# A change to a kernel

A Trainium2 kernel in Tile. Each change is traced through the code before it is run; then its result is given, and at the end why.

## The inputs

From the reference program:

~~~python
D_MODEL = 1024
BATCH = 1
SEQ = 1024
DEPTH = 2
GRID_W = 64
CTX_LEN = 256
N_HEADS_A = 4
DH_A = 64
DV_A = 2 * DH_A
WIDTH_A = N_HEADS_A * DV_A
N_HEADS_B = 4
DK_B = 64
DV_B = 64
WIDTH_BK = N_HEADS_B * DK_B
WIDTH_B = N_HEADS_B * DV_B
FN_GROUPS = 4
FN_GROUP_DIM = 64
WIDTH_C = FN_GROUPS * FN_GROUP_DIM
MIX_WIDTH = WIDTH_A + WIDTH_B + WIDTH_C
PROJ_SIZES = (WIDTH_A, WIDTH_A, WIDTH_A, WIDTH_BK, WIDTH_BK, WIDTH_BK, WIDTH_B, WIDTH_B, WIDTH_C)
PROJ_WIDTH = 3 * WIDTH_A + 3 * WIDTH_BK + 2 * WIDTH_B + WIDTH_C
D_FF = 2816
CONV_W = 3
Q_BLOCK = 128
CHUNK = 64
ROPE_BASE = 10000.0
EPS = 1e-6
kernel_name = 'hybrid_diffattn_hgrn2_fnet_convffn_dit'
_drawn_inputs = setup_inputs
def setup_inputs(seed: int = 0) -> dict:
    key = jax.random.key(seed)
    ks = jax.random.split(key, 20)
    f32 = jnp.float32
    def nrm(k, shape, s):
        return s * jax.random.normal(k, shape, f32)
    return {
        'x': nrm(ks[0], (BATCH, SEQ, D_MODEL), 1.0),
        'c': nrm(ks[1], (BATCH, D_MODEL), 1.0),
        'ctx': nrm(ks[2], (BATCH, CTX_LEN, D_MODEL), 1.0),
        'c_ctx': nrm(ks[3], (D_MODEL,), 1.0),
        'w_ada': nrm(ks[4], (DEPTH, D_MODEL, 6 * D_MODEL), 0.5 * D_MODEL ** -0.5),
        'b_ada': nrm(ks[5], (DEPTH, 6 * D_MODEL), 0.02),
        'norm1_w': 1.0 + nrm(ks[6], (DEPTH, D_MODEL), 0.05),
        'norm2_w': 1.0 + nrm(ks[7], (DEPTH, D_MODEL), 0.05),
        'w_in': nrm(ks[8], (DEPTH, D_MODEL, PROJ_WIDTH), D_MODEL ** -0.5),
        'lam_qk': nrm(ks[9], (DEPTH, 4, DH_A), 0.1),
        'subln_w': 1.0 + nrm(ks[10], (DEPTH, DV_A), 0.05),
        'lb_param': nrm(ks[11], (DEPTH, 2, WIDTH_BK), 0.5),
        'hgrn_norm_w': 1.0 + nrm(ks[12], (DEPTH, DV_B), 0.05),
        'w_fnet': nrm(ks[13], (DEPTH, WIDTH_C, WIDTH_C), WIDTH_C ** -0.5),
        'w_out': nrm(ks[14], (DEPTH, MIX_WIDTH, D_MODEL), MIX_WIDTH ** -0.5),
        'w_up': nrm(ks[15], (DEPTH, D_MODEL, 2 * D_FF), D_MODEL ** -0.5),
        'conv_w': jnp.array([0.0, 1.0, 0.0], f32)[None, :, None] + nrm(ks[16], (DEPTH, CONV_W, 2 * D_FF), 0.2),
        'conv_b': nrm(ks[17], (DEPTH, 2 * D_FF), 0.02),
        'w_down': nrm(ks[18], (DEPTH, D_FF, D_MODEL), D_FF ** -0.5),
        'final_norm_w': 1.0 + nrm(ks[19], (D_MODEL,), 0.05),
    }
def setup_inputs(seed=0):
    import zlib
    import numpy as np
    out = dict(_drawn_inputs(seed))
    spreads = {}
    factors = {'norm1_w': 2.907,
     'lam_qk': 8.0,
     'subln_w': 4.249,
     'hgrn_norm_w': 8.0,
     'conv_b': 6.539,
     'norm2_w': 4.65}
    for name, (base, spread) in spreads.items():
        noise = np.random.default_rng([zlib.crc32(name.encode()), seed]).standard_normal(out[name].shape)
        drawn = base * np.exp(spread * noise) if base else spread * noise
        out[name] = __import__('jax').numpy.asarray(drawn.astype(out[name].dtype))
    for name, factor in factors.items():
        out[name] = (out[name] * factor).astype(out[name].dtype)
    return out
~~~

## The kernel

This version passes the check below. Parts that the changes do not touch are left out, as marked.

~~~python
import math
from contextlib import ExitStack
import concourse.bass as bass
import concourse.tile as tile
from concourse import mybir
from concourse._compat import with_exitstack
F32 = mybir.dt.float32
F32R = mybir.dt.float32r
AF = mybir.ActivationFunctionType
ALU = mybir.AluOpType
AX = mybir.AxisListType
PSUM = bass.MemoryType.PSUM
P = 128
D = 1024
KD = D // P
CTX = 256
LAT = 1024
T = CTX + LAT
DEPTH = 2
NH = 4
DH = 64
CH = 64
NLEV = 7
SG = 256
EB, AHEAD, PC = 2, 1, 1
DFF = 2816
NF = DFF // P
EPS = 1e-6
LAT_CH = [(256, 512), (768, 512)]
CTX_CH = [(0, 256)]
SM = {}
_n = 0
for _l in range(DEPTH):
    for _name, _w in (("b_ada", 48), ("n1", 8), ("n2", 8), ("cw", 132), ("cb", 44), ("sub", 1), ("hg", 1), ("lb", 4)):
# ... lines 35 to 41 stand in the diff
    CST[_name] = (_n, _w)
    _n += _w
NCST = _n
ROPE_ORDER = [*range(0, 16), *range(32, 48), *range(16, 32), *range(48, 64)]
W_TILES = [*range(8), *range(12, 18), *range(20, 24)]
WT = {n: i for i, n in enumerate(W_TILES)}
def segs(chunks):
    return [(t0 + a, SG) for t0, n in chunks for a in range(0, n, SG)]
def cap(t, off, *dims):
# ... lines 51 to 57 stand in the diff
    cp = ctx.enter_context(tc.tile_pool(name="const", bufs=1))
    wp = ctx.enter_context(tc.tile_pool(name="w", bufs=3))
    dp = ctx.enter_context(tc.tile_pool(name="dram", bufs=1, space=bass.MemoryType.DRAM))
    cs = cp.tile([P, NCST], F32, name="cs")
    sm = cp.tile([P, NSM], F32, name="sm")
    DMA.dma_start(out=sm, in_=small)
    DMA.dma_start(out=cs, in_=cst)
    def C(name):
        o, w = CST[name]
        return cs[:, o:o + w]
    ident, ones, bdiag = C("id"), C("ones"), C("bd")
    eps_t = cp.tile([P, 1], F32, name="eps_t")
    V.memset(eps_t, EPS)
    one_t = cp.tile([P, 1], F32, name="one_t")
    V.memset(one_t, 1.0)
    vd = [dp.tile([3, T, 256], F32, name=f"vd{l}") for l in range(DEPTH)]
    pj = [dp.tile([NH, 2, P, T], F32, name=f"pj{l}") for l in range(DEPTH)]
    ud = [dp.tile([2, P, T], F32, name=f"ud{l}") for l in range(DEPTH)]
    mgd = [dp.tile([8, P, T], F32, name=f"mgd{l}") for l in range(DEPTH)]
    xsd = dp.tile([KD, P, T], F32, name="xsd")
    csd = dp.tile([2, D], F32, name="csd")
    mod = [[cp.tile([P, 48], F32, name=f"mod{l}_{s}") for s in range(2)] for l in range(DEPTH)]
    scl = [[cp.tile([P, 16], F32, name=f"scl{l}_{s}") for s in range(2)] for l in range(DEPTH)]
# ... lines 81 to 83 left out
    def mark(label):
        if dbg is not None:
            dbg(label)
    def modcol(l, s, part, k):
        return mod[l][s][:, part * 8 + k: part * 8 + k + 1]
    def load_w(src, n=1024):
        raw = wp.tile([P, 1024], F32, tag="wr", bufs=2, name="wr")
        DMA.dma_start(out=raw[:, :n], in_=src)
        hi = wp.tile([P, 1024], F32R, tag="wh", name="wh")
        S.copy(out=hi[:, :n], in_=raw[:, :n])
        lo = wp.tile([P, 1024], F32R, tag="wl", bufs=2, name="wl")
        G.tensor_tensor(out=lo[:, :n], in0=raw[:, :n], in1=hi[:, :n], op=ALU.subtract)
        return hi, lo
    def terms3(kw):
        first, second = [], []
        for w, c, h in kw:
            first += [(w[0][:, c:c + P], h[0]), (w[0][:, c:c + P], h[1])]
            second.append((w[1][:, c:c + P], h[0]))
        return first + second
    def ada_tiles(pool, l, s, tiles, cb, eng_of, bufs=2):
        for n in tiles:
            raw = pool.tile([P, D], F32, tag="adaw", bufs=bufs, name="adaw")
            DMA.dma_start(out=raw, in_=wada[l, n])
            for si in s:
                acc = mod[l][si][:, n:n + 1]
                junk = pool.tile([P, D], F32, tag="adaj", bufs=1, name="adaj")
                if eng_of() is V:
                    V.scalar_tensor_tensor(out=junk, in0=raw, scalar=1.0, in1=cb[si], op0=ALU.mult, op1=ALU.mult, accum_out=acc)
# ... lines 112 to 128 stand in the diff
            t = pool.tile([P, D], F32, tag=f"cb{s}", bufs=1, name="cb")
            DMA.dma_start(out=t, in_=csd[s].partition_broadcast(P))
            cb.append(t)
        return cb
# ... lines 133 to 174 stand in the diff
        last = l == DEPTH - 1
        lo = 256 if last else 0
        both = LAT_CH + CTX_CH
        qch = LAT_CH if last else both
        epool = tc.tile_pool(name=f"stage{l}", bufs=2, side="right")
        ep = epool.__enter__()
        with tc.tile_pool(name=f"psg{l}", bufs=3, space=PSUM) as psg:
            def gemm(nt, chunks, evac):
                w = load_w(win[l, nt])
                for t0, n in chunks:
                    ps = psg.tile([P, 512], F32, tag="g", name="g")
                    for i, (a, b) in enumerate(terms3([(w, k * P, hs[k]) for k in range(KD)])):
                        PE.matmul(ps[:, :n], lhsT=a, rhs=b[:, t0:t0 + n], start=(i == 0), stop=(i == 3 * KD - 1))
                    evac(ps[:, :n], t0, n)
            def gemm_v(j):
                ws = [load_w(winv[l, j, i]) for i in range(2)]
                terms = []
                for i, w in enumerate(ws):
                    for k in range(4):
                        for wi, hi in ((0, 0), (0, 1), (1, 0)):
                            terms.append((wi, hs[i * 4 + k][hi], w[wi][:, k * 256:(k + 1) * 256]))
                terms.sort(key=lambda x: x[0])
                for i in range(T // P):
                    ps = psg.tile([P, 512], F32, tag="g", name="gv")
                    for m, (_, a, b) in enumerate(terms):
                        PE.matmul(ps[:, :256], lhsT=a[:, i * P:(i + 1) * P], rhs=b, start=(m == 0), stop=(m == len(terms) - 1))
                    st = ep.tile([P, 512], F32, tag="st", name="st")
                    S.copy(out=st[:, :256], in_=ps[:, :256])
                    DMA.dma_start(out=vd[l][j, i * P:(i + 1) * P, :], in_=st[:, :256])
            def spill(dst):
                def f(ps, t0, n):
                    st = ep.tile([P, 512], F32, tag="st", name="st")
                    S.copy(out=st[:, :n], in_=ps)
                    DMA.dma_start(out=dst[:, t0:t0 + n], in_=st[:, :n])
# ... lines 209 to 212 left out
            with tc.tile_pool(name=f"psx{l}", bufs=5, space=PSUM) as psx:
                with tc.tile_pool(name=f"hgrn{l}", bufs=1, side="right") as gp:
                    mark("hgrn0")
                    hgrn_pair(l, 0, gp, psx, gemm, gemm_v, both, qch)
                    mark("fill0")
                    head(0)
                    head(1)
                    mark("hgrn1")
# ... lines 221 to 226 left out
                zpools = [tc.tile_pool(name=f"za{l}", bufs=1, side="right")]
                zps = [zpools[0].__enter__()]
                rpool = tc.tile_pool(name=f"rope{l}", bufs=2, side="right")
# ... lines 230 to 237 left out
                def late(h):
# ... lines 239 to 241 left out
                    for isq in range(2):
                        for t0, n in (qch if isq else CTX_CH + LAT_CH):
                            cs_ = slice(t0, t0 + n)
                            raw = rpp.tile([P, 512], F32, tag="raw", bufs=1, name="raw")
                            DMA.dma_start(out=raw[:, :n], in_=pj[l][h, isq, :, cs_])
                            if t0 >= CTX:
                                rp = rpp.tile([P, 2, 512], F32, tag="rp", bufs=1, name="rp")
                                DMA.dma_start(out=rp, in_=rope[:, :, t0 - CTX:t0 - CTX + n])
                                rot = rpp.tile([P, 512], F32, tag="rot", bufs=1, name="rot")
                                for b in range(4):
                                    DMA.dma_start(out=rot[b * 32:b * 32 + 32, :], in_=pj[l][h, isq, (b ^ 1) * 32:(b ^ 1) * 32 + 32, cs_])
                                V.tensor_tensor(out=raw, in0=raw, in1=rp[:, 0, :], op=ALU.mult)
                                G.tensor_tensor(out=rot, in0=rot, in1=rp[:, 1, :], op=ALU.mult)
                                V.tensor_tensor(out=raw, in0=raw, in1=rot, op=ALU.add)
                            hi = rpp.tile([P, 512], F32R, tag="hi", bufs=1, name="hi")
                            lw = rpp.tile([P, 512], F32R, tag="lw", bufs=1, name="lw")
                            scale = DH ** -0.5 if isq else 1.0
                            S.activation(out=hi[:, :n], in_=raw[:, :n], func=AF.Copy, scale=scale)
                            V.scalar_tensor_tensor(out=lw[:, :n], in0=raw[:, :n], scalar=scale, in1=hi[:, :n], op0=ALU.mult, op1=ALU.subtract)
                            for c in range(2):
                                r, ro = rows[c], rows[1 - c]
                                to = [(zq, r, hi), (zq, ro, hi), (zl, r, lw)] if isq else [(zk, r, hi), (zk, ro, lw)]
                                for z, rr, part in to:
                                    DMA.dma_start(out=z[rr, c, cs_].bitcast(F32), in_=part[r, :n].bitcast(F32))
                    return zk, zq, zl
                mark("fnet")
                with tc.tile_pool(name=f"fnet{l}", bufs=1, side="right") as fp:
                    fnet(l, fp, psx, not last)
                    mark("fill2")
                    ztiles(0)
                    zs = [late(0)]
                    head(3)
                    gemm_v(1)
                hpool.__exit__(None, None, None)
        zpools.append(tc.tile_pool(name=f"zb{l}", bufs=1, side="right"))
        zps.append(zpools[1].__enter__())
        ztiles(1)
        MA = (4, 5, 6)
        with tc.tile_pool(name=f"mga{l}", bufs=len(MA), side="left") as mga:
            with tc.tile_pool(name=f"att{l}", bufs=2, side="left") as ap, tc.tile_pool(name=f"psa{l}", bufs=2, space=PSUM) as pst:
                mark("att")
                attention(l, ap, zs, lambda h: zs.append(late(h)), pst)
                mark("mga")
                ms = load_merge(l, MA, mga, last)
            zpools[1].__exit__(None, None, None)
            rpool.__exit__(None, None, None)
            zpools[0].__exit__(None, None, None)
            epool.__exit__(None, None, None)
            xpool = tc.tile_pool(name=f"x{l + 1}", bufs=1, side="right")
            xp = xpool.__enter__()
# ... lines 292 to 304 stand in the diff
            mh = mgp.tile([P, T], F32R, tag="mh", name="mh")
            ml = mgp.tile([P, T], F32R, tag="ml", name="ml")
            for t0, n in LAT_CH + ([] if last else CTX_CH):
                raw = mgp.tile([P, 512], F32, tag="mraw", bufs=2, name="mraw")
                DMA.dma_start(out=raw[:, :n], in_=mgd[l][k, :, t0:t0 + n])
                S.copy(out=mh[:, t0:t0 + n], in_=raw[:, :n])
# ... lines 311 to 317 stand in the diff
            w = load_w(wout[l, d])
            for t0, n in LAT_CH + ([] if last else CTX_CH):
                ps = psg.tile([P, 512], F32, tag="g", name="g")
                for i, (a, b) in enumerate(terms3([(w, k * P, m) for k, m in ms])):
# ... lines 322 to 327 stand in the diff
        S.activation(out=w[:, :n], in_=w[:, :n], func=AF.Exp, scale=-1.0)
        S.activation(out=w[:, :n], in_=w[:, :n], func=AF.Ln, bias=one_t)
        g = gp.tile([P, 512], F32, tag="g", bufs=2, name="g")
        V.scalar_tensor_tensor(out=g[:, :n], in0=ps, scalar=0.0, in1=w[:, :n], op0=ALU.min, op1=ALU.subtract)
        if want_m:
            V.scalar_tensor_tensor(out=w[:, :n], in0=ps, scalar=0.0, in1=w[:, :n], op0=ALU.max, op1=ALU.add)
        return g, w
    def hgrn_pair(l, p, gp, psx, gemm, gemm_v, both, qch):
        last = l == DEPTH - 1
        NCK = T // CH
        kk = gp.tile([P, 2, T], F32, tag="kk", name="kk")
        uw = gp.tile([P, 2, T], F32, tag="uw", name="uw")
        tb = gp.tile([P, 2, NCK], F32, tag="tb", name="tb")
        q = gp.tile([P, T], F32, tag="q", name="q")
        vt = gp.tile([P, T // P, P], F32, tag="vt", name="vt")
        ds = gp.tile([P, 2, NCK, CH], F32, tag="ds", name="ds")
        def zev(d):
            def f(ps, t0, n):
                g, m = logsig(gp, ps, n, True)
                if last:
                    i = d * 2 + p
                    a, l1, l1a = (lbt[:, j, i:i + 1] for j in range(3))
                    S.activation(out=kk[:, d, t0:t0 + n], in_=m[:, :n], func=AF.Exp, scale=-1.0, bias=l1)
                    S.activation(out=m[:, :n], in_=g[:, :n], func=AF.Abs, bias=l1a)
                    S.activation(out=m[:, :n], in_=m[:, :n], func=AF.Exp, scale=-1.0)
                    S.activation(out=m[:, :n], in_=m[:, :n], func=AF.Ln, bias=one_t)
                    V.tensor_scalar(out=g[:, :n], in0=g[:, :n], scalar1=l1, scalar2=a, op0=ALU.add, op1=ALU.max)
                    V.tensor_tensor(out=g[:, :n], in0=g[:, :n], in1=m[:, :n], op=ALU.add)
                else:
                    S.activation(out=kk[:, d, t0:t0 + n], in_=m[:, :n], func=AF.Exp, scale=-1.0)
                V.tensor_tensor_scan(out=uw[:, d, t0:t0 + n], data0=C("rst")[:, :n], data1=g[:, :n], initial=0.0,
                                     op0=ALU.mult, op1=ALU.add)
                c0, nk = t0 // CH, n // CH
                V.tensor_copy(out=tb[:, d, c0:c0 + nk], in_=uw[:, d, t0:t0 + n].rearrange("p (c t) -> p c t", t=CH)[:, :, CH - 1])
                if d == 1:
                    V.tensor_tensor(out=uw[:, 1, t0:t0 + n], in0=uw[:, 1, t0:t0 + n], in1=g[:, :n], op=ALU.subtract)
            return f
        def qev(ps, t0, n):
            S.copy(out=q[:, t0:t0 + n], in_=ps)
        def gev(ps, t0, n):
            g, _ = logsig(gp, ps, n, False)
            S.activation(out=g[:, :n], in_=g[:, :n], func=AF.Exp)
            V.tensor_tensor(out=g[:, :n], in0=ps, in1=g[:, :n], op=ALU.mult)
            DMA.dma_start(out=mgd[l][4 + p, :, t0:t0 + n], in_=g[:, :n])
# ... lines 372 to 379 left out
        for t0, n in segs(both):
            g0, ng = t0 // P, n // P
            kt = gp.tile([P, 2, SG], F32, tag="A", bufs=2, name="kt")
# ... lines 383 to 409 left out
        S.activation(out=dec, in_=tb, func=AF.Exp)
# ... lines 411 to 416 left out
        before = [{orders[d][i]: orders[d][i - 1] for i in range(1, NCK)} for d in range(2)]
# ... lines 418 to 420 left out
        for t0, n in segs(qch):
            g0, ng, c0, nk = t0 // P, n // P, t0 // CH, n // CH
            e2 = gp.tile([P, 2, SG], F32, tag="A", bufs=2, name="e2")
# ... lines 424 to 434 left out
            for lev in range(NLEV):
                A = gp.tile([P, SG], F32, tag=f"LA{lev}", bufs=1, name="LA")
# ... lines 437 to 471 left out
            for g in range(ng):
                for j in range(2):
                    c = c0 + 2 * g + j
                    ops = psx.tile([P, CH], F32, tag="x", name="ops")
                    for h in range(2):
                        r = slice(h * 64, h * 64 + 64)
                        todo = [d for d in range(2) if c in before[d]]
# ... lines 479 to 485 left out
            sq = gp.tile([P, SG], F32, tag="sq", bufs=1, name="sq")
# ... lines 487 to 498 left out
    def fnet(l, fp, psx, with_ctx):
        wf = fp.tile([P, 2, 256], F32, name="wf")
        DMA.dma_start(out=wf, in_=wfn[l])
        cm = fp.tile([P, 2, 2, P], F32, name="cm")
        DMA.dma_start(out=cm, in_=chm)
        alt = fp.tile([P, 512], F32, name="alt")
        DMA.dma_start(out=alt, in_=dft[2, 0, :, 0, :])
        for t0, L, s in ranges(with_ctx):
# ... lines 507 to 513 left out
            for i in range(2):
# ... lines 515 to 524 left out
                for lt in range(0, nl, 2):
                    n2 = min(2, nl - lt)
# ... lines 527 to 562 left out
    def attention(l, ap, zs, more, pst):
        last = l == DEPTH - 1
# ... lines 565 to 609 left out
        def values(h, qt, nk, mx, es_):
# ... lines 611 to 614 left out
            if qt % 3 == PC:
                G.tensor_scalar(out=es_[1][:, :nk], in0=es_[1][:, :nk], scalar1=mx[:, 2:3], scalar2=None, op0=ALU.mult)
                G.tensor_tensor(out=es_[0][:, :nk], in0=es_[0][:, :nk], in1=es_[1][:, :nk], op=ALU.add)
            else:
                V.scalar_tensor_tensor(out=es_[0][:, :nk], in0=es_[1][:, :nk], scalar=mx[:, 2:3], in1=es_[0][:, :nk], op0=ALU.mult, op1=ALU.add)
            at = ap.tile([P, 10, P], F32, tag="at", name="at")
            for b in range(0, nk // P, 4):
                nb = min(4, nk // P - b)
                tp = pst.tile([P, 512], F32, tag="t", name="tp")
                for j in range(nb):
                    PE.transpose(tp[:, j * P:(j + 1) * P], es_[0][:, (b + j) * P:(b + j + 1) * P], ident)
                S.copy(out=at[:, b:b + nb, :], in_=tp[:, :nb * P].rearrange("p (j v) -> p j v", v=P))
            op = pst.tile([P, P], F32, tag="t", name="op")
            for j in range(nk // P):
                PE.matmul(op, lhsT=at[:, j, :], rhs=vt[:, j, :], start=(j == 0), stop=(j == nk // P - 1))
            V.tensor_copy(out=oh[:, qt, :], in_=op)
            jk = ap.tile([P, P], F32, tag="jk", name="jk")
            S.activation(out=jk, in_=op, func=AF.Square, accum_out=st[:, 2, qt:qt + 1])
# ... lines 633 to 637 left out
        def finish():
            h, qt, a = pend.pop(0)
            values(h, qt, *a)
            if qt == qts[-1]:
                post(h)
        for h, qt in work:
            if qt == qts[0]:
                mark(f"att{h}")
            pend.append((h, qt, scores(h, qt)))
            if h + 1 < NH and qt == qts[2]:
                prep(h + 1)
            if len(pend) > AHEAD:
                finish()
        while pend:
            finish()
    def gemm_t(psp, terms, with_ctx, evac):
        pl = psp.tile([P, 1024], F32, tag="gl", bufs=3, name="gl")
        nt = len(terms)
        for i, (t0, n) in enumerate(LAT_CH):
            for j, (a, b) in enumerate(terms):
                PE.matmul(pl[:, i * 512:i * 512 + n], lhsT=a, rhs=b[:, t0:t0 + n], start=(j == 0), stop=(j == nt - 1))
        pc = None
        if with_ctx:
            pc = psp.tile([P, 256], F32, tag="gc", bufs=2, name="gc")
            for j, (a, b) in enumerate(terms):
                PE.matmul(pc, lhsT=a, rhs=b[:, 0:256], start=(j == 0), stop=(j == nt - 1))
# ... lines 664 to 673 stand in the diff
                terms = terms3([(w, k * P, hs[k]) for k in range(KD)])
                cv = fp.tile([P, T], F32, tag="cv", bufs=3, name="cv")
                def tap(j):
                    return sm[:, cw + nt * 3 + j:cw + nt * 3 + j + 1]
                def ev(ps, t0, n, s):
                    S.activation(out=cv[:, t0:t0 + n], in_=ps, func=AF.Identity, scale=tap(1), bias=sm[:, cb + nt:cb + nt + 1])
                    V.scalar_tensor_tensor(out=cv[:, t0 + 1:t0 + n], in0=ps[:, 0:n - 1], scalar=tap(0), in1=cv[:, t0 + 1:t0 + n], op0=ALU.mult, op1=ALU.add)
                    V.scalar_tensor_tensor(out=cv[:, t0:t0 + n - 1], in0=ps[:, 1:n], scalar=tap(2), in1=cv[:, t0:t0 + n - 1], op0=ALU.mult, op1=ALU.add)
                gemm_t(psp, terms, not last, ev)
                return cv
            def up(f):
                g = conv(f)
                silu = S.activation(out=g[:, lo:], in_=g[:, lo:], func=AF.Silu)
                if f == NF - 1:
                    with tc.issue_after(silu.ins):
                        S.preload_act_table_set("natural_log_exp_and_others")
                v = conv(NF + f)
                V.tensor_tensor(out=v[:, lo:], in0=g[:, lo:], in1=v[:, lo:], op=ALU.mult)
                ah = fp.tile([P, T], F32R, tag="ah", bufs=PART + 1, name="ah")
                al = fp.tile([P, T], F32R, tag="al", bufs=PART + 1, name="al")
# ... lines 694 to 700 stand in the diff
                    def ev(ps, t0, n, s, d=d):
# ... lines 702 to 733 stand in the diff
        V.tensor_tensor(out=lt, in0=lq[:, :, 0:4:2, :], in1=lq[:, :, 1:4:2, :], op=ALU.mult)
        ls = pre.tile([P, DEPTH, 2], F32, tag="ls", name="ls")
        V.tensor_reduce(out=ls, in_=lt, axis=AX.X, op=ALU.add)
        S.activation(out=ls, in_=ls, func=AF.Exp)
        for l in range(DEPTH):
            li = 0.8 - 0.6 * math.exp(-0.3 * l)
            V.tensor_tensor(out=nlam[:, l:l + 1], in0=ls[:, l, 1:2], in1=ls[:, l, 0:1], op=ALU.subtract)
            V.tensor_scalar(out=nlam[:, l:l + 1], in0=nlam[:, l:l + 1], scalar1=-li, scalar2=None, op0=ALU.add)
            V.tensor_scalar(out=subw[:, l:l + 1], in0=sm[:, SM["sub", l]:SM["sub", l] + 1], scalar1=1.0 - li, scalar2=None, op0=ALU.mult)
        x0, x1 = (sm[:, SM["lb", i]:SM["lb", i] + 4] for i in range(2))
        lw = pre.tile([P, 3, 4], F32, tag="lw", name="lw")
        V.tensor_tensor(out=lw[:, 0, :], in0=x0, in1=x1, op=ALU.max)
        V.tensor_tensor(out=lw[:, 1, :], in0=x0, in1=lw[:, 0, :], op=ALU.subtract)
        V.tensor_tensor(out=lw[:, 2, :], in0=x1, in1=lw[:, 0, :], op=ALU.subtract)
        lx = pre.tile([P, 3, 4], F32, tag="lx", name="lx")
        S.activation(out=lx[:, 1:3, :], in_=lw[:, 1:3, :], func=AF.Exp)
        V.tensor_tensor(out=lx[:, 0, :], in0=lx[:, 1, :], in1=lx[:, 2, :], op=ALU.add)
        S.activation(out=lx[:, 0, :], in_=lx[:, 0, :], func=AF.Ln)
# ... lines 752 to 808 stand in the diff
    def put(name, a):
        o, w = CST[name]
        cst[:, o:o + w] = a
    put("id", np.eye(P))
    put("ones", 1.0)
    bd = np.kron(np.eye(2), np.ones((64, 64)))
    put("bd", bd)
    s = np.arange(P) % CH
    t = np.arange(CH)
    mk = np.zeros((P, NLEV, CH))
    for lev in range(NLEV - 1):
        m = 1 << lev
        mk[:, lev] = (s[:, None] // (2 * m) == t[None] // (2 * m)) & (s[:, None] // m != t[None] // m)
    mk[:, NLEV - 1] = s[:, None] == t[None]
    put("mask", mk.reshape(P, -1))
    put("rst", (np.arange(512) % CH != 0)[None])
    half = DH // 2
    inv = (10000.0 ** (-np.arange(0, half, 2, dtype=np.float64) / half)).astype(f32)
    pos_r = np.repeat(np.arange(LAT // 64), 64).astype(f32)
    pos_c = np.tile(np.arange(64), LAT // 64).astype(f32)
    ar, ac = pos_r[:, None] * inv, pos_c[:, None] * inv
    ang = np.concatenate([ar, ar, ac, ac], axis=-1).astype(np.float64)
    sgn = np.where(np.arange(DH) % 32 < 16, -1.0, 1.0)
    rope = np.stack([np.cos(ang).T, (np.sin(ang) * sgn).T], axis=1)
    rope = rope[ROPE_ORDER]
    rope = np.concatenate([rope, rope], axis=0).astype(f32)
    dft = np.zeros((3, 2, P, 4, 512), f32)
    for si, L in enumerate((LAT, CTX)):
        H = L // 2
        ij = (np.arange(H)[:, None] * np.arange(H)[None]) % L
        for a, f in enumerate((np.cos, np.sin)):
            m = f(2 * np.pi * ij / L)
            dft[a, si, :, :H // P, :H] = m.reshape(H // P, P, H).transpose(1, 0, 2)
    dft[2, 0, :, 0:2, :] = np.where(np.arange(1024) % 2 == 0, 1.0, -1.0).reshape(1, 2, 512)
    ij = (np.arange(64)[:, None] * np.arange(64)[None]) % 64
    chm = np.zeros((P, 2, 2, P), f32)
    for si, L in enumerate((LAT, CTX)):
        for a, f in enumerate((np.cos, np.sin)):
            chm[:, si, a] = np.kron(np.eye(2), f(2 * np.pi * ij / 64)) / math.sqrt(64 * L)
    return cst, rope, dft, chm
def _layout(np, i):
    A = np.ascontiguousarray
    i = {k: np.asarray(v) for k, v in i.items()}
    def wt(w):
        l, k, n = w.shape
        return A(w.reshape(l, k // P, P, n // P, P).transpose(0, 3, 2, 1, 4)).reshape(l, n // P, P, k)
    def cols(v):
        return v.reshape(-1, P).T
    xt = np.concatenate([i["ctx"][0], i["x"][0]], axis=0).T.reshape(KD, P, T)
    small = np.zeros((P, NSM), np.float32)
    for l in range(DEPTH):
        def put(name, a):
            small[:, SM[name, l]:SM[name, l] + a.shape[1]] = a
        put("b_ada", cols(i["b_ada"][l]))
        put("n1", cols(i["norm1_w"][l]))
        put("n2", cols(i["norm2_w"][l]))
        put("cw", i["conv_w"][l].reshape(3, 44, P).transpose(2, 1, 0).reshape(P, 132))
        put("cb", cols(i["conv_b"][l]))
        put("sub", i["subln_w"][l].reshape(P, 1))
# ... lines 868 to 873 stand in the diff
    return {
# ... lines 875 to 880 stand in the diff
        "wout": wt(i["w_out"]),
        "wup": wt(i["w_up"]),
        "wdown": A(i["w_down"].reshape(DEPTH, NF, P, D)),
        "wfn": A(i["w_fnet"].reshape(DEPTH, 2, P, 256).transpose(0, 2, 1, 3)),
        "small": small,
        "lam4": A(np.broadcast_to(i["lam_qk"][None], (P, DEPTH, 4, DH))),
        "cst": cst, "rope": rope, "dft": dft, "chm": chm,
    }
def kernel(**inputs):
    import numpy as _np
    import concourse.bacc as _bacc
    import concourse.tile as _tile
    from concourse import mybir as _mybir
    from concourse.bass_utils import run_bass_kernel_spmd as _run
    nc = _bacc.Bacc("TRN2", target_bir_lowering=False, num_devices=1)
    arrays = _layout(_np, inputs)
    args = {k: nc.dram_tensor(k, a.shape, _mybir.dt.from_np(a.dtype), kind="ExternalInput").ap() for k, a in arrays.items()}
    args["out"] = nc.dram_tensor("out", (KD, P, LAT), _mybir.dt.float32, kind="ExternalOutput").ap()
    with _tile.TileContext(nc, schedule_with_timeline_sim=True) as tc:
        backbone(tc, **args)
    r = _run(nc, [arrays], core_ids=[0])
    o = r.results[0]["out"]
    return _np.ascontiguousarray(o.reshape(D, LAT).T).reshape(1, LAT, D)
~~~

## The check

Each version is built for the chip and then run in the instruction-level simulator with its race detector on. The run must end, and the outputs must be finite and agree with the reference within bounds. A version can fail by a data race, a semaphore race, a deadlock, NaN or inf, wrong values, a read of memory that it has not written, or a refusal by the build. The simulator fills memory that was never written with NaN and refuses most reads of bytes that still belong to an earlier tile. Tile gives a tile its slot at its first write; tiles of one tag take their slots in the order in which the code first writes them, while other ready work may be reordered; a deadlock over slots is found when the kernel is built. The race detector takes semaphore waits and drains, with what follows from them, as order. Queue order serves between TensorE's matmuls and transposes, except in the row-tile case below; on another engine it does not order a compute instruction's write after an earlier compute instruction's read, whatever the distance. It also counts as data races, when nothing orders them, two engines on one PSUM bank and 32-partition quadrant, reads included; two matmuls from different row tiles of one tiling mode into one bank and quadrant; and two Pool instructions in which different Q7 cores both read or both write the same 16 partitions, the cores being counted from each operand's start partition. A wait on an engine's compute instruction covers its earlier compute instructions. Most reads of SBUF or PSUM bytes last written under another tensor's name are refused, padding included.

## Change 1, to the kernel above

~~~diff
--- before.py
+++ after.py
@@ -35,7 +35,8 @@
         SM[_name, _l] = _n
         _n += _w
 SM["fin"] = _n
-NSM = _n + 8
+SM["c"] = _n + 8
+NSM = _n + 24
 CST = {}
 _n = 0
 for _name, _w in (("id", 128), ("ones", 128), ("bd", 128), ("mask", NLEV * CH), ("rst", 512)):
@@ -51,7 +52,7 @@
     a = t[:, :] if len(t.shape) == 2 else t
     return bass.AP(a.tensor, a.offset + off, [list(a.ap[0])] + [list(d) for d in dims])
 @with_exitstack
-def backbone(ctx: ExitStack, tc: tile.TileContext, xt, cvec, wada, win, winv, wout, wup, wdown, wfn,
+def backbone(ctx: ExitStack, tc: tile.TileContext, xt, cvec, wada, wada0, win, winv, wout, wup, wdown, wfn,
              small, lam4, cst, rope, dft, chm, out, dbg=None):
     nc = tc.nc
     V, S, G, PE, DMA = nc.vector, nc.scalar, nc.gpsimd, nc.tensor, nc.sync
@@ -112,17 +113,28 @@
                 else:
                     G.tensor_tensor(out=junk, in0=raw, in1=cb[si], op=ALU.mult)
                     S.activation(out=junk, in_=junk, func=AF.Copy, accum_out=acc)
-    def silu_c(pool):
-        cb = []
-        for s in range(2):
-            t = pool.tile([P, D], F32, tag=f"cb{s}", bufs=1, name="cb")
-            DMA.dma_start(out=t, in_=cvec[s].partition_broadcast(P))
-            silu = S.activation(out=t, in_=t, func=AF.Silu)
-            DMA.dma_start(out=csd[s], in_=t[0:1, :])
-            cb.append(t)
+    def ada_start(pool, psp):
+        row = pool.tile([2, D], F32, tag="crow", bufs=1, name="crow")
+        DMA.dma_start(out=row, in_=cvec)
+        S.activation(out=row, in_=row, func=AF.Silu)
+        DMA.dma_start(out=csd, in_=row)
+        ct = pool.tile([P, KD, 2], F32, tag="ct", bufs=1, name="ct")
+        silu = S.activation(out=ct, in_=sm[:, SM["c"]:SM["c"] + 16].rearrange("p (k s) -> p k s", s=2), func=AF.Silu)
         with tc.issue_after(silu.ins):
             S.preload_act_table_set("natural_log_exp_and_others")
-        return cb
+        for i in range(12):
+            n0 = (i // 2) * 2 + (i % 2) * 8 if i < 8 else 2 * i
+            w = pool.tile([P, KD, 256], F32, tag="adaw", bufs=3, name="adaw")
+            DMA.dma_start(out=w, in_=wada0[i])
+            ps = psp.tile([P, 2, 2], F32, tag="ada", bufs=2, name="adap")
+            for j in range(2):
+                for k in range(KD):
+                    PE.matmul(ps[:, j, :], lhsT=w[:, k, j * P:(j + 1) * P], rhs=ct[:, k, :], start=(k == 0), stop=(k == KD - 1))
+            o = SM["b_ada", 0] + n0
+            for s in range(2):
+                V.tensor_tensor(out=mod[0][s][:, n0:n0 + 2], in0=ps[:, :, s], in1=sm[:, o:o + 2], op=ALU.add)
+                if i < 8 and i % 2:
+                    mod_scale(0, s, 0, n0 - 8, n0 - 6)
     def load_c(pool, n):
         cb = []
         for s in range(n):
@@ -133,42 +145,58 @@
     def mod_bias(l, s, n0, n1):
         o = SM["b_ada", l]
         V.tensor_tensor(out=mod[l][s][:, n0:n1], in0=mod[l][s][:, n0:n1], in1=sm[:, o + n0:o + n1], op=ALU.add)
-    def mod_scale(l, s, which):
+    def mod_scale(l, s, which, k0=0, k1=KD):
         o = SM["n1" if which == 0 else "n2", l]
         part = 1 if which == 0 else 4
-        V.scalar_tensor_tensor(out=scl[l][s][:, which * 8:which * 8 + 8], in0=mod[l][s][:, part * 8:part * 8 + 8],
-                               scalar=1.0, in1=sm[:, o:o + 8], op0=ALU.add, op1=ALU.mult)
+        V.scalar_tensor_tensor(out=scl[l][s][:, which * 8 + k0:which * 8 + k1], in0=mod[l][s][:, part * 8 + k0:part * 8 + k1],
+                               scalar=1.0, in1=sm[:, o + k0:o + k1], op0=ALU.add, op1=ALU.mult)
     def ranges(with_ctx):
         return [(256, 1024, 0)] + ([(0, 256, 1)] if with_ctx else [])
-    def rstd_of(xs, with_ctx, np_, psp, src_psum_tags=("gl", "gc"), nbuf=(3, 2)):
-        lo = 0 if with_ctx else 256
-        pl = psp.tile([P, 1024], F32, tag=src_psum_tags[0], bufs=nbuf[0], name="ssl")
-        pc = psp.tile([P, 256], F32, tag=src_psum_tags[1], bufs=nbuf[1], name="ssc") if with_ctx else None
-        for k in range(KD):
-            sq = np_.tile([P, T], F32, tag="sq", bufs=2, name="sq")
-            S.activation(out=sq[:, lo:], in_=xs[k][:, lo:], func=AF.Square)
+    class Rstd:
+        def __init__(self, with_ctx, acc, tmp):
+            self.lo = 0 if with_ctx else CTX
+            self.with_ctx, self.acc, self.tmp, self.n = with_ctx, acc, tmp, 0
+        def add(self, x, chunks=None):
+            r = slice(self.lo, T)
+            if self.n == 0:
+                S.activation(out=self.acc[:, r], in_=x[:, r], func=AF.Square)
+            else:
+                sq = self.tmp()
+                S.activation(out=sq[:, r], in_=x[:, r], func=AF.Square)
+                V.tensor_tensor(out=self.acc[:, r], in0=self.acc[:, r], in1=sq[:, r], op=ALU.add)
+            self.n += 1
+        def finish(self, psp, tags=("gl", "gc"), nbuf=(3, 2)):
+            acc = self.acc
+            pl = psp.tile([P, 1024], F32, tag=tags[0], bufs=nbuf[0], name="ssl")
             for i, (t0, n) in enumerate(LAT_CH):
-                PE.matmul(pl[:, i * 512:i * 512 + n], lhsT=ones, rhs=sq[:, t0:t0 + n], start=(k == 0), stop=(k == KD - 1))
-            if with_ctx:
-                PE.matmul(pc, lhsT=ones, rhs=sq[:, 0:256], start=(k == 0), stop=(k == KD - 1))
-        rs = np_.tile([P, T], F32, tag="rs", bufs=1, name="rs")
-        for t0, n, s in ranges(with_ctx):
-            S.activation(out=rs[:, t0:t0 + n], in_=(pl if s == 0 else pc), func=AF.Ln, scale=1.0 / D, bias=eps_t)
-            S.activation(out=rs[:, t0:t0 + n], in_=rs[:, t0:t0 + n], func=AF.Exp, scale=-0.5)
-        return rs
-    def modulated(xs, rs, l, which, with_ctx, np_, hp):
-        lo = 0 if with_ctx else 256
+                PE.matmul(pl[:, i * 512:i * 512 + n], lhsT=ones, rhs=acc[:, t0:t0 + n], start=True, stop=True)
+            if self.with_ctx:
+                pc = psp.tile([P, 256], F32, tag=tags[1], bufs=nbuf[1], name="ssc")
+                PE.matmul(pc, lhsT=ones, rhs=acc[:, 0:256], start=True, stop=True)
+            for t0, n, s in ranges(self.with_ctx):
+                S.activation(out=acc[:, t0:t0 + n], in_=(pl if s == 0 else pc), func=AF.Ln, scale=1.0 / D, bias=eps_t)
+                S.activation(out=acc[:, t0:t0 + n], in_=acc[:, t0:t0 + n], func=AF.Exp, scale=-0.5)
+            return acc
+    def modulated(xs, rs, l, which, with_ctx, tmp, hp):
+        lo = 0 if with_ctx else CTX
         hs = []
         for k in range(KD):
-            t = np_.tile([P, T], F32, tag="t", bufs=2, name="t")
-            V.tensor_tensor(out=t[:, lo:], in0=xs[k][:, lo:], in1=rs[:, lo:], op=ALU.mult)
-            for t0, n, s in ranges(with_ctx):
-                S.activation(out=t[:, t0:t0 + n], in_=t[:, t0:t0 + n], func=AF.Identity, scale=scl[l][s][:, which * 8 + k:which * 8 + k + 1],
-                             bias=modcol(l, s, 0 if which == 0 else 3, k))
+            t = tmp()
             hh = hp.tile([P, T], F32R, tag=f"hh{k}", name="hh")
             hl = hp.tile([P, T], F32R, tag=f"hl{k}", name="hl")
-            S.copy(out=hh[:, lo:], in_=t[:, lo:])
-            (V if k % 2 == 0 else G).tensor_tensor(out=hl[:, lo:], in0=t[:, lo:], in1=hh[:, lo:], op=ALU.subtract)
+            for t0, n, s in ranges(with_ctx):
+                r = slice(t0, t0 + n)
+                bias = modcol(l, s, 0 if which == 0 else 3, k)
+                V.scalar_tensor_tensor(out=t[:, r], in0=xs[k][:, r], scalar=scl[l][s][:, which * 8 + k:which * 8 + k + 1], in1=rs[:, r],
+                                       op0=ALU.mult, op1=ALU.mult)
+                if k % 2 == 0:
+                    S.activation(out=hh[:, r], in_=t[:, r], func=AF.Identity, bias=bias)
+                    V.scalar_tensor_tensor(out=hl[:, r], in0=t[:, r], scalar=bias, in1=hh[:, r], op0=ALU.add, op1=ALU.subtract)
+                else:
+                    S.activation(out=t[:, r], in_=t[:, r], func=AF.Identity, bias=bias)
+            if k % 2:
+                S.copy(out=hh[:, lo:], in_=t[:, lo:])
+                G.tensor_tensor(out=hl[:, lo:], in0=t[:, lo:], in1=hh[:, lo:], op=ALU.subtract)
             hs.append((hh, hl))
         return hs
     def mixers(l, hs, hpool, xsrc, ada):
@@ -292,13 +320,18 @@
             xs = [xp.tile([P, T], F32, tag=f"x{k}", name="xs") for k in range(KD)]
             mark("wout")
             MB = (7, 0, 1, 2, 3)
-            with tc.tile_pool(name=f"mgb{l}", bufs=len(MB), side="left") as mgb, tc.tile_pool(name=f"psw{l}", bufs=6, space=PSUM) as psg:
+            npool = tc.tile_pool(name=f"ns{l}", bufs=1, side="right")
+            np_ = npool.__enter__()
+            norm = Rstd(not last, np_.tile([P, T], F32, tag="acc", name="acc"), lambda: np_.tile([P, T], F32, tag="sq", bufs=2, name="sq"))
+            with tc.tile_pool(name=f"mgb{l}", bufs=len(MB), side="left") as mgb, tc.tile_pool(name=f"psw{l}", bufs=8, space=PSUM) as psg:
                 with tc.tile_pool(name=f"ada{l}", bufs=1, side="left") as pre:
+                    if last:
+                        ada(pre, 0)
                     ms += load_merge(l, MB, mgb, last)
-                    wout_all(l, xs, ms, psg, xsrc, last)
+                    wout_all(l, xs, ms, psg, xsrc, last, norm)
                     mark("ada")
-                    ada(pre)
-        return xs, xpool
+                    ada(pre, 1)
+        return xs, xpool, norm, npool
     def load_merge(l, ks, mgp, last):
         ms = []
         for k in ks:
@@ -311,7 +344,7 @@
                 G.tensor_tensor(out=ml[:, t0:t0 + n], in0=raw[:, :n], in1=mh[:, t0:t0 + n], op=ALU.subtract)
             ms.append((k, (mh, ml)))
         return ms
-    def wout_all(l, xs, ms, psg, xsrc, last):
+    def wout_all(l, xs, ms, psg, xsrc, last, norm):
         lo = 256 if last else 0
         for d in range(KD):
             DMA.dma_start(out=xs[d][:, lo:], in_=xsrc[d][:, lo:])
@@ -322,6 +355,7 @@
                     PE.matmul(ps[:, :n], lhsT=a, rhs=b[:, t0:t0 + n], start=(i == 0), stop=(i == 3 * KD - 1))
                 V.scalar_tensor_tensor(out=xs[d][:, t0:t0 + n], in0=ps[:, :n], scalar=modcol(l, 0 if t0 else 1, 2, d), in1=xs[d][:, t0:t0 + n],
                                        op0=ALU.mult, op1=ALU.add)
+            norm.add(xs[d])
     def logsig(gp, ps, n, want_m):
         w = gp.tile([P, 512], F32, tag="w", bufs=2, name="w")
         S.activation(out=w[:, :n], in_=ps, func=AF.Abs)
@@ -664,10 +698,10 @@
         evac(pl, 256, 1024, 0)
         if with_ctx:
             evac(pc, 0, 256, 1)
-    def phase_c(l, xs, hs, psp, side, PART=2):
+    def phase_c(l, xs, hs, psp, fp, norm, PART=2):
         last = l == DEPTH - 1
         lo = 256 if last else 0
-        with tc.tile_pool(name=f"ffn{l}", bufs=2, side=side) as fp:
+        if True:
             cw, cb = SM["cw", l], SM["cb", l]
             def conv(nt):
                 w = load_w(wup[l, nt])
@@ -694,7 +728,7 @@
                 S.copy(out=ah[:, lo:], in_=v[:, lo:])
                 V.tensor_tensor(out=al[:, lo:], in0=v[:, lo:], in1=ah[:, lo:], op=ALU.subtract)
                 return ah, al
-            def down(fs):
+            def down(fs, end=False):
                 ws = [(load_w(wdown[l, f]), a) for f, a in fs]
                 for d in range(KD):
                     terms = terms3([(w, d * P, act) for w, act in ws])
@@ -702,32 +736,43 @@
                         V.scalar_tensor_tensor(out=xs[d][:, t0:t0 + n], in0=ps, scalar=modcol(l, s, 5, d), in1=xs[d][:, t0:t0 + n],
                                                op0=ALU.mult, op1=ALU.add)
                     gemm_t(psp, terms, not last, ev)
+                    if end:
+                        norm.add(xs[d])
             todo = []
             for f in range(NF):
                 todo.append((f, up(f)))
                 if len(todo) == PART + 1:
                     down(todo[:PART])
                     todo = todo[PART:]
-            down(todo)
+            down(todo, True)
     turn = [0]
     def eng():
         turn[0] += 1
-        return G if turn[0] % 5 in (1, 3) else V
+        return G if turn[0] % 3 == 1 else V
     xpool = tc.tile_pool(name="x0", bufs=1, side="right")
     xp = xpool.__enter__()
     xs = [xp.tile([P, T], F32, tag=f"x{k}", name="xs") for k in range(KD)]
     prepool = tc.tile_pool(name="pre0", bufs=1, side="right")
-    pre0 = prepool.__enter__()
-    cb0 = silu_c(pre0)
+    pre = prepool.__enter__()
+    pspool = tc.tile_pool(name="ps0", bufs=1, space=PSUM)
+    ps0 = pspool.__enter__()
+    n1 = tc.tile_pool(name="n1", bufs=1, side="right")
+    np_ = n1.__enter__()
+    hpool = tc.tile_pool(name="h0", bufs=1, side="left")
+    hp = hpool.__enter__()
+    mark("norm1_0")
+    def ntmp():
+        return np_.tile([P, T], F32, tag="t", bufs=2, name="t")
+    norm = Rstd(True, np_.tile([P, T], F32, tag="acc", name="acc"), ntmp)
     for k in range(KD):
         DMA.dma_start(out=xs[k], in_=xt[k])
+        norm.add(xs[k])
+    rs = norm.finish(ps0, nbuf=(1, 1))
     mark("ada_first")
-    with tc.tile_pool(name="pre", bufs=1, side="left") as pre:
-        ada_tiles(pre, 0, (0, 1), range(8, 16), cb0, eng, 8)
-        ada_tiles(pre, 0, (0, 1), range(0, 8), cb0, eng, 8)
-        for s in range(2):
-            mod_bias(0, s, 0, 16)
-            mod_scale(0, s, 0)
+    ada_start(pre, ps0)
+    mark("mod1_0")
+    hs = modulated(xs, rs, 0, 0, True, ntmp, hp)
+    if True:
         lq = pre.tile([P, DEPTH, 4, DH], F32, tag="lq", name="lq")
         DMA.dma_start(out=lq, in_=lam4)
         lt = pre.tile([P, DEPTH, 2, DH], F32, tag="lt", name="lt")
@@ -752,57 +797,59 @@
         V.tensor_tensor(out=lbt[:, 0, :], in0=lw[:, 2, :], in1=lx[:, 0, :], op=ALU.subtract)
         V.tensor_tensor(out=lbt[:, 1, :], in0=lw[:, 1, :], in1=lx[:, 0, :], op=ALU.subtract)
         V.tensor_tensor(out=lbt[:, 2, :], in0=x0, in1=x1, op=ALU.subtract)
-    def ada0(pre):
+    for p_ in (n1, pspool, prepool, xpool):
+        p_.__exit__(None, None, None)
+    def ada0(pre, part):
         cb = load_c(pre, 2)
         for ll, tiles in ((0, range(24, 48)), (1, range(0, 16))):
             ada_tiles(pre, ll, (0, 1), tiles, cb, eng)
             for s in range(2):
                 mod_bias(ll, s, tiles[0], tiles[-1] + 1)
                 mod_scale(ll, s, 1 - ll)
-        ada_tiles(pre, 1, (0,), range(16, 24), cb, eng)
-        mod_bias(1, 0, 16, 24)
-    def ada1(pre):
+    def ada1(pre, part):
         cb = load_c(pre, 1)
-        ada_tiles(pre, 1, (0,), range(24, 48), cb, eng)
-        mod_bias(1, 0, 24, 48)
-        mod_scale(1, 0, 1)
+        n0, n1 = ((16, 24), (24, 48))[part]
+        ada_tiles(pre, 1, (0,), range(n0, n1), cb, eng)
+        mod_bias(1, 0, n0, n1)
+        if part:
+            mod_scale(1, 0, 1)
     for l in range(DEPTH):
         last = l == DEPTH - 1
-        mark(f"norm1_{l}")
-        hpool = tc.tile_pool(name=f"h{l}", bufs=1, side="left")
-        hp = hpool.__enter__()
-        with tc.tile_pool(name=f"n1{l}", bufs=1, side="right") as np_, tc.tile_pool(name=f"psn{l}", bufs=1, space=PSUM) as psn:
-            rs = rstd_of(xs, True, np_, psn, nbuf=(1, 1))
-            hs = modulated(xs, rs, l, 0, True, np_, hp)
-        if l == 0:
-            ada_tiles(pre0, 0, (0, 1), range(16, 24), cb0, eng)
-            for s in range(2):
-                mod_bias(0, s, 16, 24)
-            prepool.__exit__(None, None, None)
-        else:
+        src = [xt[k] for k in range(KD)] if l == 0 else [xsd[k] for k in range(KD)]
+        xs, xpool, norm, npool = mixers(l, hs, hpool, src, ada0 if l == 0 else ada1)
+        pspool = tc.tile_pool(name=f"psbc{l}", bufs=1, space=PSUM)
+        psp = pspool.__enter__()
+        h2pool = tc.tile_pool(name=f"h2{l}", bufs=1, side="left")
+        hp = h2pool.__enter__()
+        mark(f"norm2_{l}")
+        with tc.tile_pool(name=f"n2{l}", bufs=2, side="right") as n2:
+            rs = norm.finish(psp)
+            hs = modulated(xs, rs, l, 1, not last, lambda: n2.tile([P, T], F32, tag="t", name="t"), hp)
+        npool.__exit__(None, None, None)
+        mark(f"ffn_{l}")
+        fpool = tc.tile_pool(name=f"ffn{l}", bufs=2, side="right")
+        fp = fpool.__enter__()
+        def ftmp():
+            return fp.tile([P, T], F32, tag="cv", bufs=3, name="t")
+        norm = Rstd(not last, fp.tile([P, T], F32R, tag="ah", bufs=3, name="acc").bitcast(F32), ftmp)
+        phase_c(l, xs, hs, psp, fp, norm)
+        rs = norm.finish(psp)
+        h2pool.__exit__(None, None, None)
+        if not last:
+            mark("norm1_1")
             for k in range(KD):
                 DMA.dma_start(out=xsd[k][:, CTX:], in_=xs[k][:, CTX:])
-        xpool.__exit__(None, None, None)
-        src = [xt[k] for k in range(KD)] if l == 0 else [xsd[k] for k in range(KD)]
-        xs, xpool = mixers(l, hs, hpool, src, ada0 if l == 0 else ada1)
-        with tc.tile_pool(name=f"psbc{l}", bufs=1, space=PSUM) as psp:
-            with tc.tile_pool(name=f"h2{l}", bufs=1, side="left") as hp:
-                mark(f"norm2_{l}")
-                with tc.tile_pool(name=f"n2{l}", bufs=1, side="right") as np_:
-                    rs = rstd_of(xs, not last, np_, psp)
-                    hs = modulated(xs, rs, l, 1, not last, np_, hp)
-                mark(f"ffn_{l}")
-                phase_c(l, xs, hs, psp, "right")
-            if last:
-                mark("final")
-                with tc.tile_pool(name="fin", bufs=1, side="right") as np_:
-                    rs = rstd_of(xs, False, np_, psp)
-                    for k in range(KD):
-                        o = np_.tile([P, LAT], F32, tag="o", bufs=2, name="o")
-                        V.scalar_tensor_tensor(out=o, in0=xs[k][:, CTX:], scalar=sm[:, SM["fin"] + k:SM["fin"] + k + 1], in1=rs[:, CTX:],
-                                               op0=ALU.mult, op1=ALU.mult)
-                        DMA.dma_start(out=out[k], in_=o)
-    xpool.__exit__(None, None, None)
+            hpool = tc.tile_pool(name=f"h{l + 1}", bufs=1, side="left")
+            hs = modulated(xs, rs, l + 1, 0, True, ftmp, hpool.__enter__())
+        else:
+            mark("final")
+            for k in range(KD):
+                o = ftmp()
+                V.scalar_tensor_tensor(out=o[:, CTX:], in0=xs[k][:, CTX:], scalar=sm[:, SM["fin"] + k:SM["fin"] + k + 1], in1=rs[:, CTX:],
+                                       op0=ALU.mult, op1=ALU.mult)
+                DMA.dma_start(out=out[k], in_=o[:, CTX:])
+        for p_ in (fpool, pspool, xpool):
+            p_.__exit__(None, None, None)
 def _constants(np):
     f32 = np.float32
     cst = np.zeros((P, NCST), f32)
@@ -868,6 +915,7 @@
         put("hg", np.concatenate([i["hgrn_norm_w"][l]] * 2).reshape(P, 1))
         put("lb", i["lb_param"][l].reshape(4, P).T)
     small[:, SM["fin"]:SM["fin"] + 8] = cols(i["final_norm_w"])
+    small[:, SM["c"]:SM["c"] + 16] = np.stack([cols(i["c"][0]), cols(i["c_ctx"])], axis=-1).reshape(P, 16)
     cst, rope, dft, chm = _constants(np)
     qk = np.arange(i["w_in"].shape[2])
     qk[:1024] = (np.arange(16)[:, None] * DH + np.array(ROPE_ORDER)[None]).reshape(-1)
@@ -875,6 +923,7 @@
         "xt": A(xt),
         "cvec": A(np.stack([i["c"][0], i["c_ctx"]])),
         "wada": A(i["w_ada"].transpose(0, 2, 1)).reshape(DEPTH, 48, P, D),
+        "wada0": A(i["w_ada"][0, :, :3072].reshape(KD, P, 12, 256)[:, :, [0, 4, 1, 5, 2, 6, 3, 7, 8, 9, 10, 11]].transpose(2, 1, 0, 3)),
         "win": A(wt(i["w_in"][:, :, qk])[:, W_TILES]),
         "winv": A(np.stack([i["w_in"][:, :, c:c + 256].reshape(DEPTH, 2, 4, P, 256).transpose(0, 1, 3, 2, 4).reshape(DEPTH, 2, P, 1024)
                             for c in (1024, 1280, 2304)], axis=1)),
~~~

### Trace

**Step 1. The hunks in order.**
- `SM["c"]` adds 16 columns to `sm`, so `NSM` is `_n + 24`.
- `backbone` takes `wada0`.
- `silu_c` becomes `ada_start`, with tags `crow`, `ct`, `adaw` (3 × [P,8,256]) and PSUM tag `ada` (2 slots).
- `mod_scale` takes a column range.
- `rstd_of` becomes class `Rstd`: squares are summed in `acc`, then one ones-matmul per chunk.
- `mixers` gains the pool `ns{l}`, 8 PSUM slots in `psw`, a two-part `ada` and four return values.
- `wout_all` and the last `down` call `norm.add`.
- `phase_c` receives `fp`. `eng` alternates differently.
- The prologue and the layer loop are reordered, with `acc` on tag `ah` and temporaries on tag `cv`.
- The host adds the `c` columns and `wada0`.

**Step 2. Does `wada0` match `n0`?** The host reshapes to (8,128,12,256), picks blocks [0,4,1,5,2,6,3,7,8..11] and transposes to (12,P,8,256). Trip i=0 gives n0=0, block 0. Trip i=1 gives n0=8, block 4. Trip i=5 gives 4+8=12, block 6. Trip i=7 gives 14, block 7. Trip i=8 gives 16, block 8, and i=11 gives 22, block 11. All agree. `w[:, k, j*P:(j+1)*P]` holds rows k*128+p and the columns of tile n0+j. `ct[p,k,s]` comes from `np.stack([cols(c), cols(c_ctx)], axis=-1)`, the same row index, with s=0 for the latents. `SM["c"]` starts after the 8 `fin` columns, and 8+16=24 fits `NSM`.

**Step 3. PSUM groups in `ada_start`.** `ps` is [P,2,2], in one bank. Group j=0 has 8 matmuls into two columns; group j=1 then starts with `start=(k == 0)` in the same bank and quadrants. Does that clear harm group 0? The Trainium skill's PSUM page says only bits are cleared, not data, and group 0 has had its k=7 matmul by then. Both groups need only `w` and `ct`, and both write one bank of the tile `ps`, where Tile keeps TensorE's matmuls in the code order. The columns are disjoint. The add reads `ps[:, :, s]` as its only PSUM tensor, writes SBUF, and is semaphored by Tile. A third trip reuses slot 0 after both adds.

**Step 4. Is `mod`/`scl` complete before use?** `mod_scale(0, s, 0, n0-8, n0-6)` runs at i=1,3,5,7 for k ranges 0:2, 2:4, 4:6, 6:8, and reads `mod` columns 8+k0, which is n0, just written. Shift columns 0..7 come from i=0,2,4,6. Gate columns 16..23 come from i=8..11. `ada0` fills 0:(24..47) and 1:(0..15) for both s. `ada1` part 0 fills 16..23 of layer 1, s=0, before `wout_all`, which for the last layer uses `LAT_CH` alone, hence s=0. Part 1 fills 24..47 and scales norm2 before `modulated`. For l=0 only `ada(pre, 1)` is called, and `ada0` ignores part. Nothing is missing.

**Step 5. `csd`.** `row` [2,D] loads `cvec`, gets Silu, and goes to `csd` whole. `load_c` later reads `csd[s]` broadcast. In layer 1 it is called twice on `cb0` with bufs=1; the second tile's DMA waits for the readers of the first, all earlier in code order. No cycle forms.

**Step 6. `Rstd` arithmetic.** Call 0 writes `acc` over lo:T. Calls 1..7 square into a temporary and add. The ones-matmul then sums over partitions, giving the sum over all 1024 rows. Start and stop in one instruction are right. With lo=256 the matmuls read 256:768 and 768:1280 only, all written. `add` comes after the evacuations of xs[d] in `wout_all` and after both `ev` ranges in `down`. The last `down` (f=20,21) is the only one with `end`, and it goes through d=0..7: exactly eight adds.

**Step 7. Slots of tag `ah`.** Can `acc` deadlock? Downs run at f=2,4,...,20, leaving f=20, then f=21 is added. `acc` is first written in the final down, d=0. The three slots then hold ah20, ah21 and acc; acc needs ah19 gone, whose readers are the down of (18,19), already earlier in code. `tile()` is called early, but the slot is taken at first write. The slot is legal for fp32 since `.bitcast(F32)` keeps width, and tiles here are used as APs: `cap` reads `.tensor` and `.ap` directly on one. The matmul then reads fp32 against fp32 `ones`. Tag `cv` has 3 slots; the last g and v are consumed by their product, copy and subtract before the squares need slots. It drains.

**Step 8. `modulated`.** t = x·scl·rs, then the bias. Even k: hh = rounded(t+bias), hl = (t+bias) − hh, both from unchanged t, so equal to the old split. Odd k: t is biased in place per range, then copied and subtracted over lo:. The pointer scalars are [P,1] fp32, and all inputs start at partition 0, so no mixed-quadrant pair arises. The GpSimd subtract touches SBUF only, on aligned operands. `hh` and `hl` over ctx stay unwritten in the last norm2, and `gemm_t` with `with_ctx` false does not read them.

**Step 9. PSUM budget.** ps0: ssl 2 banks, ssc 1, ada 2, total 5. `psw`: 8 slots of one bank, opened after `psa` has closed; 8. `psbc`: gl 3×2 plus gc 2×1 is 8, and `finish` uses the same tags and counts. It is opened after `mixers` returns, when `psw` is closed.

**Step 10. Pool stacks.** Right at the start: x0, pre0, n1; exits n1, pre0, x0. After `mixers`: x{l+1}, ns, n2; exits n2, ns, then ffn opens. Left: h2 is closed before h{l+1} opens, and `mixers` closes that. ffn, then x, exit last. Nesting holds. `rs` lives in ns for norm2 and in ffn for norm1_1 and the final, both open while read.

**Step 11. SBUF in bytes per partition at the prologue.** x0 40960; pre0: 4096+64+24576+2048+1024+about 160 = 31968; n1 15360; h0 81920; w 28672; const about 5376+2064+768+256+small ones, near 8700. The sum is about 207580 against about 208 KiB (224 KiB less 16 KiB). It fits by about 5 KiB; the unseen constants are the small `nlam`, `subw`, `lbt`. In wout: 40960+15360+34816+55296+20480+28672+8700 = 204284, fits. ffn: 40960+81920+46080+28672+8700 = 206332, the same content as before.

**Step 12. DRAM and output.** `xsd[k][:, CTX:]` is stored before xs is released; layer 1 reads `xsrc[d][:, 256:]`, within what was written. The final writes o[:, CTX:], 1024 wide, and sends that range to `out[k]`. `rs[:, CTX:]` is finished for l=1 too, since `norm.finish(psp)` stands before the branch.

**Step 13. Names and tables.** `ntmp`, `ftmp` and the lambdas read pools still bound and open at their calls. The local `n1` in `ada1` does not touch the pool. The preload of the activation set is only held behind the `ct` Silu; loads are placed before each function that needs one, so a Silu on `row` before or after it stays right.

**Step 14. Weighing.** No fault was met. The riskiest new access is the `acc` view on tag `ah`, closed by `todo = todo[PART:]`, which leaves one of three slots free at `down(todo, True)`. Next come the two groups in one bank of `adap`, closed by group 0 ending before group 1 starts. The remaining doubt is the thin space margin in the prologue. The forecast is that the version passes.

Verdict before the run: it passes the check (chance of passing: 84 in 100).

### Result

The version passed the check.

## Why change 1 passed

A near version read memory that it had not written, or went out of bounds:

~~~text
RuntimeError: Attempt to read data for sbuf tensor mod1_0_83 (id: 12) accessed memory that's uninitialized
~~~

From that version to this one:

~~~diff
--- before.py
+++ after.py
@@ -326,8 +326,10 @@
             with tc.tile_pool(name=f"mgb{l}", bufs=len(MB), side="left") as mgb, tc.tile_pool(name=f"psw{l}", bufs=8, space=PSUM) as psg:
                 with tc.tile_pool(name=f"ada{l}", bufs=1, side="left") as pre:
+                    if last:
+                        ada(pre, 0)
                     ms += load_merge(l, MB, mgb, last)
                     wout_all(l, xs, ms, psg, xsrc, last, norm)
                     mark("ada")
-                    ada(pre)
+                    ada(pre, 1)
         return xs, xpool, norm, npool
     def load_merge(l, ks, mgp, last):
@@ -798,5 +800,5 @@
     for p_ in (n1, pspool, prepool, xpool):
         p_.__exit__(None, None, None)
-    def ada0(pre):
+    def ada0(pre, part):
         cb = load_c(pre, 2)
         for ll, tiles in ((0, range(24, 48)), (1, range(0, 16))):
@@ -805,10 +807,11 @@
                 mod_bias(ll, s, tiles[0], tiles[-1] + 1)
                 mod_scale(ll, s, 1 - ll)
-    def ada1(pre):
+    def ada1(pre, part):
         cb = load_c(pre, 1)
-        ada_tiles(pre, 1, (0,), range(16, 48), cb, eng)
-        mod_bias(1, 0, 16, 24)
-        mod_bias(1, 0, 24, 48)
-        mod_scale(1, 0, 1)
+        n0, n1 = ((16, 24), (24, 48))[part]
+        ada_tiles(pre, 1, (0,), range(n0, n1), cb, eng)
+        mod_bias(1, 0, n0, n1)
+        if part:
+            mod_scale(1, 0, 1)
     for l in range(DEPTH):
         last = l == DEPTH - 1
~~~

The easiest place to break is the layer-1 gate. `wout_all` scales with `modcol(l, 0 if t0 else 1, 2, d)`, which for l=1 reads columns 16 to 23 of `mod[1][0]`. The change removes their old writer, `ada_tiles(pre, 1, (0,), range(16, 24), cb, eng)` in `ada0`. `ada0` now fills only columns 0 to 15 of layer 1.

What keeps it right is `if last: ada(pre, 0)` before `wout_all`. With `((16, 24), (24, 48))[part]` it runs the tiles and `mod_bias` for exactly those eight columns. `ada(pre, 1)` afterwards supplies 24 to 47, which norm2 and the FFN need.

The near version did all of `range(16, 48)` in a single `ada(pre)` placed after `wout_all`. Its message names `mod1_0_83`, the tile `mod1_0`. The instruction is not named, but the gate read is the only printed read of that tile ahead of its writer.

The rule comes from the check's text and the message: most reads of unwritten bytes are refused. Tile orders accesses from the traced code, so a writer traced later cannot serve an earlier read. The last layer evacuates only `LAT_CH`, so s=0 suffices.

On a chip. No chip run of this version is shown, and a pass in the simulator leaves that open.

The trace in hindsight. The forecast was right. Step 4 decided it: it gave every column range of `mod` that is read a writer and placed `ada1` part 0 "before `wout_all`", which is the exact line the near version lacks. Step 11 leaned on unseen small constants; its three sums recount to 207580, 204284 and 206332, and the build's acceptance settles the margin of about 5 KiB. The result also settles, for the build and the simulator, the fp32 view of an `ah` slot in step 7 and the two groups in one bank in step 3. The closing step ranked those two as riskiest and left the moved gate writer out of its ranking.

To carry over. When a change moves or splits the computation of a buffer that is filled by column ranges, list each range's first reader in traced order and check that its writer is traced earlier, separately for each layer and part.
